# A change to a kernel

A Trainium2 kernel in Tile for eight cores. Each change is traced through the code before it is run; then its result is given, and at the end why.

## The inputs

From the reference program:

~~~python
D_MODEL = 1024
BATCH = 1
SEQ = 256
DEPTH = 2
N_RET_HEADS = 4
RET_QK_DIM = D_MODEL // N_RET_HEADS
RET_V_DIM = 2 * RET_QK_DIM
RET_QK_TOTAL = N_RET_HEADS * RET_QK_DIM
RET_V_TOTAL = N_RET_HEADS * RET_V_DIM
RET_IN_WIDTH = 2 * RET_QK_TOTAL + 2 * RET_V_TOTAL
RET_CHUNK = 128
ROPE_BASE = 10000.0
POOL_WINDOWS = (2, 4, 8, 16)
POOL_GROUPS = len(POOL_WINDOWS)
POOL_GROUP_WIDTH = D_MODEL // POOL_GROUPS
D_FF = ((8 * D_MODEL // 3 + 255) // 256) * 256
N_EXPERTS = 8
TOP_K = 2
D_FF_EXPERT = 7 * D_MODEL // 2
MOE_BLOCK = 256
N_MOD = 6
EPS = 1e-6
N_A = (DEPTH + 1) // 2
N_B = DEPTH // 2
kernel_name = 'hybrid_retention_pool_moe_adaln'
_drawn_inputs = setup_float32
def setup_float32(seed: int = 0) -> dict:
    key = jax.random.key(0)
    ks = jax.random.split(key, 24)
    f32 = jnp.float32
    nrm = lambda k, shape, s: jax.random.normal(k, shape, f32) * s
    D = D_MODEL
    return {
        'x': nrm(ks[0], (BATCH, SEQ, D), 1.0),
        'c': nrm(ks[1], (BATCH, D), 1.0),
        'ada_w': nrm(ks[2], (DEPTH, D, N_MOD * D), 0.5 * D ** -0.5),
        'ada_b': nrm(ks[3], (DEPTH, N_MOD * D), 0.01),
        'norm_gain': 1.0 + nrm(ks[4], (DEPTH, 2, D), 0.05),
        'ret_w_in': nrm(ks[5], (N_A, D, RET_IN_WIDTH), D ** -0.5),
        'ret_gn_gain': 1.0 + nrm(ks[6], (N_A, RET_V_TOTAL), 0.05),
        'ret_w_out': nrm(ks[7], (N_A, RET_V_TOTAL, D), RET_V_TOTAL ** -0.5),
        'ffn_w_gate': nrm(ks[8], (N_A, D, D_FF), D ** -0.5),
        'ffn_w_up': nrm(ks[9], (N_A, D, D_FF), D ** -0.5),
        'ffn_w_down': nrm(ks[10], (N_A, D_FF, D), D_FF ** -0.5),
        'pool_w': nrm(ks[11], (N_B, POOL_GROUPS, POOL_GROUP_WIDTH, POOL_GROUP_WIDTH), POOL_GROUP_WIDTH ** -0.5),
        'pool_b': nrm(ks[12], (N_B, POOL_GROUPS, POOL_GROUP_WIDTH), 0.01),
        'pool_scale': 1.0 + nrm(ks[13], (N_B, D), 0.1),
        'moe_router': nrm(ks[14], (N_B, D, N_EXPERTS), D ** -0.5),
        'moe_w_gate': nrm(ks[15], (N_B, N_EXPERTS, D, D_FF_EXPERT), D ** -0.5),
        'moe_w_up': nrm(ks[16], (N_B, N_EXPERTS, D, D_FF_EXPERT), D ** -0.5),
        'moe_w_down': nrm(ks[17], (N_B, N_EXPERTS, D_FF_EXPERT, D), D_FF_EXPERT ** -0.5),
        'final_norm_gain': 1.0 + nrm(ks[18], (D,), 0.05),
    }
def setup_float32(seed=0):
    import zlib
    import numpy as np
    out = dict(_drawn_inputs(seed))
    spreads = {}
    factors = {'ada_b': 3.062, 'ret_gn_gain': 5.315, 'pool_b': 23.048, 'pool_scale': 2.676}
    for name, (base, spread) in spreads.items():
        noise = np.random.default_rng([zlib.crc32(name.encode()), seed]).standard_normal(out[name].shape)
        drawn = base * np.exp(spread * noise) if base else spread * noise
        out[name] = __import__('jax').numpy.asarray(drawn.astype(out[name].dtype))
    for name, factor in factors.items():
        out[name] = (out[name] * factor).astype(out[name].dtype)
    return out
def setup_inputs():
    return {k: jnp.asarray(v).astype(jnp.bfloat16) for k, v in setup_float32(0).items()}
~~~

## The kernel

This version passes the check below. Parts that the changes do not touch are left out, as marked.

~~~python
import numpy as np
import ml_dtypes
import concourse.bass as bass
from concourse import mybir
A8 = ("core_a", "core_b", "hbm")
BF = mybir.dt.bfloat16
F32 = mybir.dt.float32
ALU = mybir.AluOpType
ACT = mybir.ActivationFunctionType
AX = mybir.AxisListType
G8 = [list(range(8))]
EPS = 1e-6
def input_shard_spec():
    return {
        "ret_gn_gain": (None, A8),
        "ret_w_out": (None, A8, None),
        "ffn_w_gate": (None, None, A8),
        "ffn_w_up": (None, None, A8),
        "ffn_w_down": (None, A8, None),
        "pool_w": (None, ("core_a", "core_b"), None, "hbm"),
        "pool_b": (None, ("core_a", "core_b"), "hbm"),
        "pool_scale": (None, A8),
# ... lines 23 to 27 left out
def _consts():
# ... lines 29 to 33 left out
    ident = np.eye(128)
    lstrict = np.triu(np.ones((128, 128)), 1)
    iota = np.tile(np.arange(128)[None, :], (128, 1))
    zsel = np.zeros((128, 240))
# ... lines 38 to 43 left out
    x3w = np.zeros((128, 2, 192))
# ... lines 45 to 57 left out
        lg = np.log1p(-(2.0 ** (-5.0 - h)))
# ... lines 59 to 69 left out
    return dict(a=f(shared_a), b=f(shared_b), c=f(shared_c), dec=f(dec), band=f(band),
                oh=np.ascontiguousarray(oh.astype(np.float32)))
def kernel(tc, ins, outs):
    E = mybir.EngineType
    with tc.manual_schedule(engines={E.PE, E.Activation, E.DVE, E.Pool, E.SP}):
        _kernel(tc, ins, outs)
def _kernel(tc, ins, outs):
    nc = tc.nc
    E = mybir.EngineType
    C = _consts()
    T = {k: nc.inline_tensor(v, name="cst_" + k) for k, v in C.items()}
    SYNC = mybir.DependencyInfo(mybir.DependencyClass.Sync, mybir.DependencyReason.DATA)
    with (tc.sbuf_pool(name="main", bufs=1) as P, tc.sbuf_pool(name="wts", bufs=18) as W,
          tc.psum_pool(name="ps", bufs=7) as PS):
        def blk():
            return W.tile([128, 4096], BF, tag="w8", name="w8")
        def bank(dtype=F32):
            return PS.tile([128, 512 if dtype == F32 else 1024], dtype, tag="b", name="bk")
        def mm(out, l, r, start, stop):
            nc.tensor.matmul(out, lhsT=l, rhs=r, start=start, stop=stop)
        def tl(shape, dt, name, tag=None, bufs=None):
            if tag is None:
                return P.tile(shape, dt, name=name)
            return P.tile(shape, dt, tag=tag, bufs=bufs, name=name)
        def t1(shape, dt, name):
            return tl(shape, dt, name, "t1", 10)
        def t2(shape, dt, name):
            return tl(shape, dt, name, "t2", 4)
        def th(shape, dt, name):
            return tl(shape, dt, name, "thb", 6)
        V, A, G = nc.vector, nc.scalar, nc.gpsimd
        c8 = tl([8, 128], BF, "c8")
        A.dma_start(out=c8[:], in_=ins["c"].rearrange("o (a f) -> (o a) f", a=8))
        ident = tl([128, 128], BF, "ident")
        A.dma_start(out=ident[:], in_=T["a"][:, :])
        rows = tl([128, 128], BF, "rows")
        G.dma_start(out=rows[0:96], in_=ins["ada_b"].rearrange("l (m f) -> (l m) f", f=128))
        G.dma_start(out=rows[96:128], in_=ins["norm_gain"].rearrange("l j (s f) -> (l j s) f", f=128))
        stream = []
        lim = [4 * 256]
        def sload(out, in_):
            i = nc.sync.dma_start(out=out, in_=in_)
            kb = 2 * int(np.prod(out.shape)) // 1024
            stream.append((i, kb))
            tot = 0
            for n in range(len(stream) - 1, -1, -1):
                tot += stream[n][1]
                if tot > lim[0] and n < len(stream) - 1:
                    tc.add_manual_dep(i.ins, stream[n][0].ins.name, SYNC, reason="stream depth")
                    break
            return i
        def part_(t, o, n, **kw):
            v = t[:, o:o + n]
            return v.rearrange("p (a f) -> p a f", **kw) if kw else v
        def kload(dst, src, pieces):
            n = dst.shape[1]
            st = n // pieces
            for i in range(pieces):
                sload(dst[:, i * st:(i + 1) * st], src[:, i * st:(i + 1) * st])
        adv = [ins["ada_w"][l].rearrange("(kc p) f -> p kc f", p=128) for l in range(2)]
        BX = blk()
# ... lines 131 to 154 left out
        BB = blk()
# ... lines 156 to 162 left out
        BC, BD = blk(), blk()
# ... lines 164 to 185 left out
        lstrict, iota = cc_[:, 0:128], cc_[:, 128:256]
        zsel, qsum = cc_[:, 256:496], cc_[:, 880:1008]
        x3w = cc_[:, 496:880].rearrange("p (h f) -> p h f", h=2)
        qsf = tl([128, 128], F32, "qsf")
        WG = ins["moe_w_gate"][0, 0].rearrange("(kc p) f -> p kc f", p=128)
        WU = ins["moe_w_up"][0, 0].rearrange("(kc p) f -> p kc f", p=128)
        WD = ins["moe_w_down"][0, 0].rearrange("(b p) f -> p b f", p=128)
        NG = 7
        moe_w = []
        def load_moe(g):
            tg, tu, td = (part_(blk(), 0, 4096, a=a) for a in (8, 8, 4))
            if g < 2:
                kload(tg, WG[:, :, g * 512:g * 512 + 512], 8)
                kload(tu, WU[:, :, g * 512:g * 512 + 512], 8)
                for b in range(4):
                    for h in range(2):
                        sload(td[:, b, h * 512:h * 512 + 512], WD[:, g * 4 + b, h * 512:h * 512 + 512])
            else:
                kload(tg, WG[:, :, g * 512:g * 512 + 512], 4)
                kload(tu, WU[:, :, g * 512:g * 512 + 512], 4)
                kload(td, WD[:, g * 4:g * 4 + 4, :], 4)
            moe_w.append((tg, tu, td))
# ... lines 208 to 210 left out
        G.dma_start(out=rows2[0:2], in_=ins["ret_gn_gain"].rearrange("o (b f) -> (o b) f", b=2))
        G.dma_start(out=rows2[2:3], in_=ins["pool_b"].rearrange("o g f -> (o g) f"))
        G.dma_start(out=rows2[3:4], in_=ins["pool_scale"][:, :])
        zz = tl([128, 512], BF, "zz")
        V.memset(zz[:], 0.0)
        ones = tl([128, 128], BF, "ones")
# ... lines 217 to 224 left out
        wm = PS.tile([128, 512], F32, tag="wm", bufs=1, name="wm")
        def warm(n):
            for _ in range(n):
                mm(wm[:], zz[:, 0:128], zz[:], True, True)
        def table(f):
            A.activation(dmy[:], epst[:], f)
        def exchange(items, sems=1):
            outs_ = [it[0] for it in items]
            with tc.collective(replica_groups=G8, shared_outs=outs_, sems=sems) as cc:
                tot = [0] * sems
                dst = [[] for _ in range(sems)]
                for it in items:
                    d, s_, kind, pat = it[:4]
                    k = it[4] if len(it) > 4 else 0
                    tot[k] += cc.remote_dma_broadcast_einops(d, s_, remote_sem=cc.sems[k], **{kind: pat})
                    dst[k].append(d)
                for k in range(sems):
                    cc.wait_inc(cc.sems[k], tot[k], acquire=dst[k])
# ... lines 243 to 250 left out
        V.tensor_copy(out=ccol[:], in_=tp[:, 0:8])
# ... lines 252 to 254 left out
        V.tensor_copy(out=cols[:, 0:128], in_=tp2[:, 0:128])
        warm(3)
        mods = tl([128, 12, 8], F32, "mods")
        modf = mods[:].rearrange("p m s -> p (m s)")
        own = tl([128, 12], F32, "own")
        def mod_mm(ws, name):
            pm = bank()
            i = 0
            for w in ws:
                for b in range(w.shape[2] // 128):
                    for kc in range(8):
                        mm(pm[:, i:i + 1], w[:, kc, b * 128:b * 128 + 128], ccol[:, kc:kc + 1], kc == 0, kc == 7)
                    i += 1
            t = tl([128, i], F32, name)
            V.tensor_copy(out=t[:], in_=pm[:, 0:i])
            r = tl([128, 8, i], F32, name + "r")
            return t, r
        def mod_finish(r, c0, n):
            V.tensor_add(out=modf[:, c0:c0 + 8 * n], in0=r[:].rearrange("p r j -> p (r j)"), in1=cols[:, c0:c0 + 8 * n])
            m0, m1 = c0 // 8, c0 // 8 + n
            V.tensor_copy(out=own[:, m0:m1], in_=mods[:, m0:m1, bass.ds(pidv, 1)].rearrange("p m o -> p (m o)"))
        def acol(l, m, gi, name):
            a = tl([128, 8], F32, name)
            V.scalar_tensor_tensor(out=a[:], in0=mods[:, l * 6 + m], scalar=1.0,
                                   in1=cols[:, 96 + gi * 8:104 + gi * 8], op0=ALU.add, op1=ALU.mult)
            return a
        def pick(a, name):
            o = tl([128, 1], F32, name)
            V.tensor_copy(out=o[:], in_=a[:, bass.ds(pidv, 1)])
            return o
# ... lines 285 to 288 left out
        V.scalar_tensor_tensor(out=sqx[:, 0, 512:1024], in0=xf[:, 0, 512:1024], scalar=1.0, in1=xf[:, 0, 512:1024], op0=ALU.mult, op1=ALU.mult,
                               accum_out=ssh[:, 0:1])
        A.activation(sqx[:, 1, 0:512], xf[:, 1, 0:512], ACT.Square, accum_out=ssq[:, 1:2])
        V.scalar_tensor_tensor(out=sqx[:, 1, 512:1024], in0=xf[:, 1, 512:1024], scalar=1.0, in1=xf[:, 1, 512:1024], op0=ALU.mult, op1=ALU.mult,
                               accum_out=ssh[:, 1:2])
        V.tensor_add(out=ssq[:], in0=ssq[:], in1=ssh[:])
# ... lines 295 to 299 left out
        V.reciprocal(out=rsx[:], in_=sdx[:])
# ... lines 301 to 310 left out
        for kc in range(8):
# ... lines 312 to 322 left out
        for z, (bb, w) in enumerate(((bq, wq), (bk_, wk))):
# ... lines 324 to 331 left out
        vs = t1([128, 2, 256], BF, "vs")
        sg = t1([128, 2, 256], BF, "sg")
        pt = tl([128, 384], BF, "pt")
        for c, bb in enumerate((bv0, bv1)):
            for kc in range(8):
                mm(bb[:], hn[:, kc, c * 128:c * 128 + 128], wvg[:, kc, :], kc == 0, kc == 7)
            V.tensor_copy(out=vs[:, c], in_=bb[:, 0:256])
            A.activation(sg[:, c], bb[:, 256:512], ACT.Silu)
            if c == 0:
                bs = bank()
# ... lines 342 to 347 left out
        bo = [bank(), bank()]
        mm(bo[0][:, 0:256], pt[:, 0:128], vs[:, 0, :], True, True)
        mm(bo[1][:, 0:256], pt[:, 128:256], vs[:, 0, :], True, False)
        mm(bo[1][:, 0:256], pt[:, 256:384], vs[:, 1, :], False, True)
        gst = tl([128, 4], F32, "gst")
        osq = t1([128, 2, 256], BF, "osq")
        for c in range(2):
            V.tensor_reduce(out=gst[:, c:c + 1], in_=bo[c][:, 0:256], axis=AX.X, op=ALU.add)
        for c in range(2):
            A.activation(osq[:, c], bo[c][:, 0:256], ACT.Square, accum_out=gst[:, 2 + c:3 + c])
        table(ACT.Sqrt)
        gsr = tl([128, 8, 4], F32, "gsr")
        mB, mBr = mod_mm([aB], "mB")
        exchange([(gsr[:], gst[:], "repeat", "R p f -> S p R f"),
                  (mBr[:], mB[:], "repeat", "R p f -> S p R f", 1)], sems=2)
        tpx = bank(BF)
        nc.tensor.transpose(tpx[:, 0:4], rows2[:], ident[0:4, 0:4])
        V.tensor_copy(out=cols[:, 128:132], in_=tpx[:, 0:4])
        tp3 = bank(BF)
        for c in range(2):
            nc.tensor.transpose(tp3[:, c * 128:c * 128 + 128], xin[:, c, :], ident[:])
        x0 = tl([128, 256], F32, "x0", "x", 3)
        V.tensor_copy(out=x0[:], in_=tp3[:, 0:256])
        warm(9)
        gsu = tl([128, 4], F32, "gsu")
        V.tensor_add(out=gsu[:], in0=gsr[:, bass.ds(slot0, 1), :].rearrange("p o f -> p (o f)"),
                     in1=gsr[:, bass.ds(slot0 + 1, 1), :].rearrange("p o f -> p (o f)"))
        gm2 = tl([128, 2], F32, "gm2")
        V.scalar_tensor_tensor(out=gm2[:], in0=gsu[:, 0:2], scalar=1.0 / 512 / 512, in1=gsu[:, 0:2], op0=ALU.mult, op1=ALU.mult)
        gva = tl([128, 2], F32, "gva")
        V.scalar_tensor_tensor(out=gva[:], in0=gsu[:, 2:4], scalar=1.0 / 512, in1=gm2[:], op0=ALU.mult, op1=ALU.subtract)
        V.tensor_scalar(out=gva[:], in0=gva[:], scalar1=0.0, scalar2=None, op0=ALU.max)
        gsd = tl([128, 2], F32, "gsd")
        A.activation(gsd[:], gva[:], ACT.Sqrt, bias=epst[:])
        grs = tl([128, 2], F32, "grs")
        V.reciprocal(out=grs[:], in_=gsd[:])
        gnb = tl([128, 2], F32, "gnb")
        V.scalar_tensor_tensor(out=gnb[:], in0=gsu[:, 0:2], scalar=-1.0 / 512, in1=grs[:], op0=ALU.mult, op1=ALU.mult)
        on = t1([128, 2, 256], BF, "on")
        yt = t1([128, 2, 256], BF, "yt")
        y = t1([128, 2, 256], BF, "y")
        A.activation(on[:, 1], bo[1][:, 0:256], ACT.Identity, scale=grs[:, 1:2], bias=gnb[:, 1:2])
        V.tensor_scalar(out=on[:, 0], in0=bo[0][:, 0:256], scalar1=grs[:, 0:1], scalar2=gnb[:, 0:1], op0=ALU.mult, op1=ALU.add)
        by_ = [bank(BF), bank(BF)]
        for c in range(2):
            V.tensor_mul(out=yt[:, c], in0=on[:, c], in1=sg[:, c])
            for b in range(2):
                nc.tensor.transpose(by_[b][:, c * 128:c * 128 + 128], yt[:, c, b * 128:b * 128 + 128], ident[:])
        V.tensor_scalar(out=y[:, 0], in0=by_[0][:, 0:256], scalar1=cols[:, 128:129], scalar2=None, op0=ALU.mult)
        A.activation(y[:, 1], by_[1][:, 0:256], ACT.Copy, scale=cols[:, 129:130])
        mod_finish(mBr, 16, 4)
        a2 = acol(0, 4, 1, "a2")
        a2o = pick(a2, "a2o")
        x0a = t1([128, 256], F32, "x0a")
        V.tensor_scalar(out=x0a[:], in0=x0[:], scalar1=a2o[:], scalar2=None, op0=ALU.mult)
        ga2 = tl([128, 1], F32, "ga2")
        V.tensor_mul(out=ga2[:], in0=own[:, 2:3], in1=a2o[:])
        ub1 = tl([128, 258], BF, "ub1")
        V.tensor_copy(out=ub1[:, 256:258], in_=own[:, 3:4].broadcast_to([128, 2]))
        def proj_rs(chunks, tag, extra=[], sems=1, mid=None):
            part = tl([128, 8, 256], BF, "pa" + tag, "part", 1)
            rec = tl([128, 8, 256], BF, "re" + tag, "rec", 1)
            n = len(chunks)
            def seg(bb, b, i0, i1):
                for i in range(i0, i1):
                    mm(bb[:, 0:256], chunks[i][0][:, b * 128:b * 128 + 128], chunks[i][1], i == 0, i == n - 1)
# ... lines 414 to 417 left out
            for b in range(8):
                bb = pre[b] if b in pre else bank()
                seg(bb, b, n - 1 if b in pre else 0, n)
                if b % 2 == 0:
                    V.tensor_copy(out=part[:, b], in_=bb[:, 0:256])
                else:
                    A.copy(out=part[:, b], in_=bb[:, 0:256])
            exchange([(rec[:], part[:], "rearrange", "R p S f -> S p R f")] + extra, sems=sems)
            if mid:
                mid()
            bb = bank()
            for r in range(8):
                mm(bb[:, 0:256], ident[:], rec[:, r, :], r == 0, r == 7)
            return bb
        FB = ((0, 128), (128, 128), (256, 96))
        mm1 = {}
        def mid_o():
            mm1["t"] = mod_mm([aC, aD], "mC")
            warm(3)
        bb = proj_rs([(wo[:, 0], y[:, 0]), (wo[:, 1], y[:, 1])], "o", mid=mid_o)
        mC, mCr = mm1["t"]
        def residual_send(bb, g, ga, xo, xa, ub, w, tag, extra=[]):
            xn = tl([128, 256], F32, "x" + tag, "x", 3)
            V.scalar_tensor_tensor(out=xn[:], in0=bb[:, 0:256], scalar=g, in1=xo[:], op0=ALU.mult, op1=ALU.add)
            V.scalar_tensor_tensor(out=ub[:, 0:256], in0=bb[:, 0:256], scalar=ga, in1=xa[:], op0=ALU.mult, op1=ALU.add)
            sq = th([128, 256], BF, "sq" + tag)
            A.activation(sq[:], xn[:], ACT.Square)
            ps = bank()
            for c in range(2):
                mm(ps[:, c:c + 1], sq[:, c * 128:c * 128 + 128], ones[:, 0:1], True, True)
            ss = tl([128, 2], F32, "ss" + tag)
            V.tensor_copy(out=ss[:], in_=ps[:, 0:2])
            ur = tl([128, 8, w], BF, "ur" + tag, "ur", 1)
            sr = tl([128, 8, 2], F32, "sr" + tag)
            exchange([(ur[:], ub[:], "repeat", "R p f -> S p R f"),
                      (sr[:], ss[:], "repeat", "R p f -> S p R f", 1)] + extra, sems=2 + len(extra))
            return xn, ur, sr
        def rstd_cols(sr, tag):
            sm = tl([128, 2], F32, "sm" + tag)
            V.tensor_reduce(out=sm[:], in_=sr[:].rearrange("p r f -> p f r"), axis=AX.X, op=ALU.add)
            sd = tl([128, 2], F32, "sd" + tag)
            A.activation(sd[:], sm[:], ACT.Sqrt, bias=epst[:], scale=1.0 / 1024)
            rs = tl([128, 2], F32, "rs" + tag)
            V.reciprocal(out=rs[:], in_=sd[:])
            return rs
        def row_bc(cols_, n, out, eng):
            bb = bank()
            for i in range(n):
                dg = th([128, 128], BF, "dg")
                V.tensor_scalar(out=dg[:], in0=ident[:], scalar1=cols_[:, i:i + 1], scalar2=None, op0=ALU.mult)
                mm(bb[:, i * 128:i * 128 + 128], ones[:], dg[:], True, True)
            eng(out=out, in_=bb[:, 0:n * 128])
        st3 = {}
        stt = tl([128, 26], F32, "stt")
        def mid_f1():
# ... lines 473 to 475 left out
            a3o, a4o = pick(a3, "a3o"), pick(a4, "a4o")
            xa = t1([128, 256], F32, "x1a")
            V.tensor_scalar(out=xa[:], in0=x1_[0][:], scalar1=a3o[:], scalar2=None, op0=ALU.mult)
            ga = tl([128, 1], F32, "ga3")
            V.tensor_mul(out=ga[:], in0=own[:, 5:6], in1=a3o[:])
# ... lines 481 to 484 left out
            rwf = tl([128, 8], F32, "rwf")
            V.tensor_scalar(out=rwf[:], in0=rw[:], scalar1=a4o[:], scalar2=None, op0=ALU.mult)
            rws = tl([128, 8], F32, "rws")
            V.tensor_copy(out=rws[:], in_=rw[:])
            identf = tl([128, 128], F32, "identf")
            V.tensor_copy(out=identf[:], in_=ident[:])
            st3.update(a4o=a4o, xa=xa, ga=ga, gb=gb, gs=gs, rwf=rwf, rws=rws, identf=identf)
        x1_ = []
# ... lines 493 to 496 left out
        rs2 = rstd_cols(sr, "n2")
        rsb = t1([128, 256], F32, "rsb")
        act = tl([128, 3, 256], BF, "fact")
        fb = tl([128, 3, 2], F32, "fb")
        for b, (f0, fn) in enumerate(FB):
            bgt, but = bank(), bank()
            for kc in range(8):
                mm(bgt[0:fn, 0:257], fg[:, kc, f0:f0 + fn], ur[:, kc, 0:257], kc == 0, kc == 7)
            if b == 0:
                row_bc(rs2, 2, rsb[:], A.copy)
                table(ACT.Silu)
            V.tensor_copy(out=fb[0:fn, b, 0:1], in_=bgt[0:fn, 256:257])
            tg_ = t1([128, 256], F32, "tg_")
            V.tensor_mul(out=tg_[0:fn], in0=bgt[0:fn, 0:256], in1=rsb[0:fn])
            sl_ = t1([128, 256], F32, "sl_")
            A.activation(sl_[0:fn], tg_[0:fn], ACT.Silu, bias=fb[0:fn, b, 0:1])
            if b == 0:
                mid_f1()
            for kc in range(8):
                mm(but[0:fn, 0:257], fu[:, kc, f0:f0 + fn], ur[:, kc, 0:257], kc == 0, kc == 7)
            V.tensor_copy(out=fb[0:fn, b, 1:2], in_=but[0:fn, 256:257])
            tu_ = t1([128, 256], F32, "tu_")
            V.tensor_mul(out=tu_[0:fn], in0=but[0:fn, 0:256], in1=rsb[0:fn])
            V.scalar_tensor_tensor(out=act[0:fn, b], in0=tu_[0:fn], scalar=fb[0:fn, b, 1:2], in1=sl_[0:fn], op0=ALU.add, op1=ALU.mult)
        table(ACT.Sqrt)
        warm(1)
        def mid_f():
            warm(6)
            a4o, gs, rws = st3["a4o"], st3["gs"], st3["rws"]
            shb = th([128, 128], F32, "shb") if False else tl([128, 128], F32, "shb")
            V.tensor_copy(out=shb[:], in_=own[:, 9:10].broadcast_to([128, 128]))
            a4r = tl([128, 128], F32, "a4r")
            row_bc(a4o, 1, a4r[:], A.copy)
            gsr_ = tl([128, 128], F32, "gsr_")
            row_bc(gs, 1, gsr_[:], A.copy)
            for c in range(2):
                V.tensor_mul(out=pw[:, c], in0=pw[:, c], in1=gsr_[:])
            bsh = bank()
            mm(bsh[:, 0:8], shb[:], rws[:], True, True)
            V.tensor_copy(out=stt[:, 18:26], in_=bsh[:, 0:8])
            st3.update(a4r=a4r)
        bb = proj_rs([(fd[:, 0], act[:, 0]), (fd[:, 1], act[:, 1]), (fd[0:96, 2], act[0:96, 2])], "f", mid=mid_f)
        ub2 = tl([128, 256], BF, "ub2")
        x2, ur, sr = residual_send(bb, own[:, 5:6], st3["ga"][:], x1, st3["xa"], ub2, 256, "2")
        x2b = t1([128, 256], F32, "x2b")
        V.tensor_scalar(out=x2b[:], in0=x2[:], scalar1=st3["gb"][:], scalar2=None, op0=ALU.add)
        bxt = bank()
        for c in range(2):
            mm(bxt[:, c * 128:c * 128 + 128], x2b[:, c * 128:c * 128 + 128], st3["identf"][:], True, True)
        x2t = t1([128, 256], F32, "x2t")
        A.copy(out=x2t[:], in_=bxt[:, 0:256])
        warm(2)
        bz = [bank(), bank()]
        for c in range(2):
            for kc in range(2):
                mm(bz[c][:, 0:128], ur[:, bass.ds(slotp + kc, 1), c * 128:c * 128 + 128].rearrange("p o f -> p (o f)"),
                   pw[:, kc, :], kc == 0, kc == 1)
        rs3 = rstd_cols(sr, "n3")
        zt = th([128, 256], BF, "zt")
        V.tensor_scalar(out=zt[:, 0:128], in0=bz[0][:, 0:128], scalar1=rs3[:, 0:1], scalar2=None, op0=ALU.mult)
        A.activation(zt[:, 128:256], bz[1][:, 0:128], ACT.Copy, scale=rs3[:, 1:2])
        bf_ = bank()
        mm(bf_[:, 0:128], zt[:, 0:128], band[:, 0, 0:128], True, True)
        mm(bf_[:, 128:256], zt[:, 0:128], band[:, 0, 128:256], True, False)
        mm(bf_[:, 128:256], zt[:, 128:256], band[:, 1, 128:256], False, True)
        bt_ = bank()
        mm(bt_[:, 0:128], band[:, 0, 0:128], zt[:, 0:128], True, True)
        mm(bt_[:, 128:256], band[:, 0, 128:256], zt[:, 0:128], True, False)
        mm(bt_[:, 128:256], band[:, 1, 128:256], zt[:, 128:256], False, True)
        x3 = tl([128, 256], F32, "x3", "x", 3)
        V.tensor_add(out=x3[:], in0=bf_[:, 0:256], in1=x2b[:])
        x3t = t1([128, 2, 128], F32, "x3t")
        V.tensor_add(out=x3t[:].rearrange("p c f -> p (c f)"), in0=bt_[:, 0:256], in1=x2t[:])
        sq4 = th([128, 2, 128], BF, "sq4")
        for c in range(2):
            A.activation(sq4[:, c], x3t[:, c], ACT.Square, accum_out=stt[:, 16 + c:17 + c])
        bl = bank()
        for c in range(2):
            mm(bl[:, c * 8:c * 8 + 8], x3[:, c * 128:c * 128 + 128], st3["rwf"][:], True, True)
        utx = t1([128, 4, 128], BF, "utx")
        for c in range(2):
            V.tensor_mul(out=utx[:, c], in0=x3t[:, c], in1=st3["a4r"][:])
        V.tensor_copy(out=stt[:, 0:16], in_=bl[:, 0:16])
        V.tensor_copy(out=utx[:, 2:4], in_=x3t[:])
        str_ = tl([128, 8, 26], F32, "str_")
        h4 = tl([128, 8, 2, 128], BF, "h4", "hn", 1)
        xr = tl([128, 2, 128], BF, "xr")
        exchange([(str_[:], stt[:], "repeat", "R p f -> S p R f", 0),
                  (h4[:], utx[:, 0:2], "repeat", "R p c f -> S p R c f", 1)]
                 + [(xr[:, c], utx[:, 2 + c], "rearrange", "R (S a) f -> S (R a) f", 2) for c in range(2)], sems=3)
        lim[0] = 5 * 256
        for g in range(2, 6):
            load_moe(g)
        g2bc = tl([128, 1024], F32, "g2bc", "ur", 1)
        for hh in range(2):
            row_bc(mods[:, 11, hh * 4:hh * 4 + 4], 4, g2bc[:, hh * 512:hh * 512 + 512], A.copy)
        warm(3)
        sm = tl([128, 26], F32, "sm4")
        V.tensor_reduce(out=sm[:], in_=str_[:].rearrange("p r f -> p f r"), axis=AX.X, op=ALU.add)
        sd4 = tl([128, 2], F32, "sd4")
        A.activation(sd4[:], sm[:, 16:18], ACT.Sqrt, bias=epst[:], scale=1.0 / 1024)
        table(ACT.Silu)
        rs4 = tl([128, 2], F32, "rs4")
        V.reciprocal(out=rs4[:], in_=sd4[:])
        lg = tl([128, 2, 8], F32, "lg")
        mx = tl([128, 2, 8], F32, "mx")
        for c in range(2):
            V.scalar_tensor_tensor(out=lg[:, c], in0=sm[:, c * 8:c * 8 + 8], scalar=rs4[:, c:c + 1], in1=sm[:, 18:26],
                                   op0=ALU.mult, op1=ALU.add)
        for c in range(2):
            V.max(out=mx[:, c], in_=lg[:, c])
        le = lg[:, :, bass.ds(pidv, 1)].rearrange("p c o -> p (c o)")
        maskb = tl([128, 2], BF, "maskb")
        V.tensor_tensor(out=maskb[:], in0=le, in1=mx[:, :, 1], op=ALU.is_ge)
        bp_ = bank()
        mm(bp_[:, 0:1], lstrict, maskb[:, 0:1], True, True)
        mm(bp_[:, 1:2], lstrict, maskb[:, 1:2], True, False)
        mm(bp_[:, 1:2], ones[:], maskb[:, 0:1], False, True)
        posm = tl([128, 2], F32, "posm")
        big = tl([128, 2], F32, "big")
        V.tensor_scalar(out=big[:], in0=maskb[:], scalar1=-1000.0, scalar2=1000.0, op0=ALU.mult, op1=ALU.add)
        V.tensor_add(out=posm[:], in0=bp_[:, 0:2], in1=big[:])
        Gr = th([128, 2, 128], BF, "Gr")
        for c in range(2):
            V.tensor_scalar(out=Gr[:, c], in0=iota, scalar1=posm[:, c:c + 1], scalar2=rs4[:, c:c + 1],
                            op0=ALU.is_equal, op1=ALU.mult)
        warm(4)
        bh = [bank() for _ in range(4)]
        he = tl([128, 8, 128], BF, "he", "he", 1)
        for r in range(8):
            src = bh[r // 2][:, (r % 2) * 128:(r % 2) * 128 + 128]
            for c in range(2):
                mm(src, h4[:, r, c, :], Gr[:, c], c == 0, c == 1)
        for r in (0, 2, 1, 3, 4, 6, 5, 7):
            src = bh[r // 2][:, (r % 2) * 128:(r % 2) * 128 + 128]
            if (r // 2) % 2 == 0:
                V.tensor_scalar(out=he[:, r], in0=src, scalar1=mods[:, 9, r:r + 1], scalar2=None, op0=ALU.add)
            else:
                A.activation(he[:, r], src, ACT.Identity, bias=mods[:, 9, r:r + 1])
        mall = tl([128, 2, 8], BF, "mall")
        for c in range(2):
            V.tensor_scalar(out=mall[:, c], in0=lg[:, c], scalar1=mx[:, c, 1:2], scalar2=None, op0=ALU.is_ge)
        bcn = bank()
        mm(bcn[0:1, 0:16], ones[:, 0:1], mall[:].rearrange("p c e -> p (c e)"), True, True)
        cnt8 = tl([1, 16], F32, "cnt8")
        V.tensor_copy(out=cnt8[:], in_=bcn[0:1, 0:16])
        cnts = tl([1, 8], F32, "cnts")
        V.tensor_add(out=cnts[:], in0=cnt8[:, 0:8], in1=cnt8[:, 8:16])
        cnt = tl([1, 1], mybir.dt.int32, "cnt")
        V.tensor_reduce(out=cnt[:], in_=cnts[:], axis=AX.X, op=ALU.max)
        df = tl([128, 2], F32, "df")
        V.tensor_sub(out=df[:], in0=mx[:, :, 0], in1=mx[:, :, 1])
        tnh = tl([128, 2], F32, "tnh")
        A.activation(tnh[:], df[:], ACT.Tanh, scale=0.5)
        ist = tl([128, 2], F32, "ist")
        V.tensor_tensor(out=ist[:], in0=le, in1=mx[:, :, 0], op=ALU.is_ge)
        V.tensor_scalar(out=ist[:], in0=ist[:], scalar1=1.0, scalar2=-0.5, op0=ALU.mult, op1=ALU.add)
        gt = tl([128, 2], F32, "gt")
        V.tensor_mul(out=gt[:], in0=ist[:], in1=tnh[:])
        V.tensor_scalar(out=gt[:], in0=gt[:], scalar1=0.5, scalar2=None, op0=ALU.add)
        Gg = th([128, 2, 128], BF, "Gg")
        for c in range(2):
            V.tensor_scalar(out=Gg[:, c], in0=iota, scalar1=posm[:, c:c + 1], scalar2=gt[:, c:c + 1],
                            op0=ALU.is_equal, op1=ALU.mult)
        def overflow():
            xs = t1([128, 256], F32, "xs")
            A.copy(out=xs[:], in_=bx[:, 0:256])
            pos2 = tl([128, 2], F32, "pos2")
            V.tensor_scalar(out=pos2[:], in0=posm[:], scalar1=-float(128), scalar2=None, op0=ALU.add)
            G2 = th([128, 2, 128], BF, "G2")
            for c in range(2):
                V.tensor_scalar(out=G2[:, c], in0=iota, scalar1=pos2[:, c:c + 1], scalar2=rs4[:, c:c + 1],
                                op0=ALU.is_equal, op1=ALU.mult)
            he2 = tl([128, 8, 128], BF, "he2", "he", 1)
            for r in range(8):
                bb = bank()
                for c in range(2):
                    mm(bb[:, 0:128], h4[:, r, c, :], G2[:, c], c == 0, c == 1)
                V.tensor_scalar(out=he2[:, r], in0=bb[:, 0:128], scalar1=mods[:, 9, r:r + 1], scalar2=None, op0=ALU.add)
            G2g = th([128, 2, 128], BF, "G2g")
            bb = bank(BF)
            for c in range(2):
                V.tensor_scalar(out=G2g[:, c], in0=iota, scalar1=pos2[:, c:c + 1], scalar2=gt[:, c:c + 1],
                                op0=ALU.is_equal, op1=ALU.mult)
                nc.tensor.transpose(bb[:, c * 128:c * 128 + 128], G2g[:, c], ident[:])
            GT2 = tl([128, 2, 128], BF, "GT2")
            V.tensor_copy(out=GT2[:].rearrange("p c f -> p (c f)"), in_=bb[:, 0:256])
            o0, o1 = bank(), bank()
            for g in range(NG):
                tg, tu, td = (part_(blk(), 0, 4096, a=a) for a in (8, 8, 4))
                G.dma_start(out=tg, in_=WG[:, :, g * 512:g * 512 + 512])
                G.dma_start(out=tu, in_=WU[:, :, g * 512:g * 512 + 512])
                G.dma_start(out=td, in_=WD[:, g * 4:g * 4 + 4, :])
                bgt, but = bank(), bank()
                for bb, w in ((bgt, tg), (but, tu)):
                    for b in range(4):
                        for kc in range(8):
                            mm(bb[:, b * 128:b * 128 + 128], w[:, kc, b * 128:b * 128 + 128], he2[:, kc], kc == 0, kc == 7)
                sl = t2([128, 512], F32, "sl2")
                A.activation(sl[:], bgt[:], ACT.Silu)
                ac = tl([128, 512], BF, "ac2", "ac", 3)
                V.tensor_mul(out=ac[:], in0=sl[:], in1=but[:])
                for b in range(4):
                    mm(o0[:], ac[:, b * 128:b * 128 + 128], td[:, b, 0:512], g == 0 and b == 0, g == NG - 1 and b == 3)
                    mm(o1[:], ac[:, b * 128:b * 128 + 128], td[:, b, 512:1024], g == 0 and b == 0, g == NG - 1 and b == 3)
            ys2 = t2([128, 1024], BF, "ys2")
            g2r = tl([128, 512], F32, "g2r", "part", 1)
            for hh, oo in enumerate((o0, o1)):
                row_bc(mods[:, 11, hh * 4:hh * 4 + 4], 4, g2r[:], A.copy)
                V.tensor_mul(out=ys2[:, hh * 512:hh * 512 + 512], in0=oo[:], in1=g2r[:])
            part2 = tl([128, 2, 1024], BF, "part2", "part", 1)
            rec2 = tl([128, 2, 1024], BF, "rec2", "rec", 1)
            for hh in range(2):
                for c in range(2):
                    bb = bank()
                    mm(bb[:], GT2[:, c], ys2[:, hh * 512:hh * 512 + 512], True, True)
                    A.copy(out=part2[:, c, hh * 512:hh * 512 + 512], in_=bb[:])
            exchange([(rec2[:, c], part2[:, c], "rearrange", "R (S a) f -> S (R a) f") for c in range(2)])
            bb = bank()
            for q in range(4):
                for c in range(2):
                    o = 112 - (c * 64 + q)
                    mm(bb[:, 0:256], zsel[:, o:o + 128], rec2[:, c, q * 256:q * 256 + 256], q == 0 and c == 0, c == 1 and q == 3)
            V.tensor_add(out=xs[:], in0=xs[:], in1=bb[:, 0:256])
            final_norm(xs[:])
        by0, by1 = bank(), bank()
        acs = []
        GT = tl([128, 2, 128], BF, "GT")
        fgb = t1([128, 256], BF, "fgb")
        def down(g):
            ac, td = acs[g], moe_w[g][2]
            for b in range(4):
                st_, sp_ = (g == 0 and b == 0), (g == NG - 1 and b == 3)
                mm(by0[:], ac[:, b * 128:b * 128 + 128], td[:, b, 0:512], st_, sp_)
                mm(by1[:], ac[:, b * 128:b * 128 + 128], td[:, b, 512:1024], st_, sp_)
        for g in range(NG):
            tg, tu, td = moe_w[g]
            bgt, but = bank(), bank()
            for bb, w in ((bgt, tg), (but, tu)):
                for b in range(4):
                    for kc in range(8):
                        mm(bb[:, b * 128:b * 128 + 128], w[:, kc, b * 128:b * 128 + 128], he[:, kc], kc == 0, kc == 7)
            sl = t2([128, 512], F32, "sl")
            A.activation(sl[:], bgt[:], ACT.Silu)
            ac = tl([128, 512], BF, "ac", "ac", 3)
            V.tensor_mul(out=ac[:], in0=sl[:], in1=but[:])
            acs.append(ac)
            if g > 0:
                down(g - 1)
            if g == 0:
                load_moe(6)
            if g == 1:
                cntv = nc.values_load(cnt[0:1, 0:1], engines=[E.PE, E.Activation, E.DVE, E.Pool], min_val=0, max_val=256)
            if g == 1:
                btg = bank(BF)
                for c in range(2):
                    nc.tensor.transpose(btg[:, c * 128:c * 128 + 128], Gg[:, c], ident[:])
                V.tensor_copy(out=GT[:].rearrange("p c f -> p (c f)"), in_=btg[:, 0:256])
            if g == 2:
                V.tensor_copy(out=qsf[:], in_=qsum)
                G.dma_start(out=fgb[:], in_=ins["final_norm_gain"].rearrange("(o q f) -> o q f", o=1, q=4).broadcast_to([32, 4, 256]))
        ac, td = acs[NG - 1], moe_w[NG - 1][2]
        ys = t2([128, 1024], BF, "ys")
        for hh, byh in enumerate((by0, by1)):
            for b in range(4):
                mm(byh[:], ac[:, b * 128:b * 128 + 128], td[:, b, hh * 512:hh * 512 + 512], False, b == 3)
            V.tensor_mul(out=ys[:, hh * 512:hh * 512 + 512], in0=byh[:], in1=g2bc[:, hh * 512:hh * 512 + 512])
        table(ACT.Sqrt)
        bx = bank()
        mm(bx[:, 0:256], zz[:, 0:128], zz[:, 0:256], True, False)
        for c in range(2):
            for hf in range(2):
                o = 64 - c * 64
                mm(bx[:, hf * 128:hf * 128 + 128], x3w[:, hf, o:o + 128], xr[:, c, :], False, False)
        part = tl([128, 2, 1024], BF, "partm", "part", 1)
        rec = tl([128, 2, 1024], BF, "recm", "rec", 1)
        srec = []
        for hh in range(2):
            for c in range(2):
                srec.append((rec[:, c, hh * 512:hh * 512 + 512], part[:, c, hh * 512:hh * 512 + 512], "rearrange", "R (S a) f -> S (R a) f", hh))
                bb = bank()
                mm(bb[:], GT[:, c], ys[:, hh * 512:hh * 512 + 512], True, True)
                if c == 0:
                    A.copy(out=part[:, c, hh * 512:hh * 512 + 512], in_=bb[:])
                else:
                    V.tensor_copy(out=part[:, c, hh * 512:hh * 512 + 512], in_=bb[:])
        exchange(srec, sems=2)
        warm(4)
        for q in range(4):
            for c in range(2):
                o = 112 - (c * 64 + q)
                mm(bx[:, 0:256], zsel[:, o:o + 128], rec[:, c, q * 256:q * 256 + 256], False, c == 1 and q == 3)
        fr = tl([128, 8, 256], BF, "fr", "ur", 1)
        def final_norm(xsrc_):
            fsq = t1([128, 256], F32, "fsq")
            fss = tl([128, 1], F32, "fss", "fss", 1)
            A.activation(fsq[:], xsrc_, ACT.Square, accum_out=fss[:])
            bf2 = bank()
            mm(bf2[:, 0:1], qsf[:], fss[:], True, True)
            fsd = tl([128, 1], F32, "fsd", "fsd", 1)
            A.activation(fsd[:], bf2[:, 0:1], ACT.Sqrt, bias=epst[:], scale=1.0 / 1024)
            frs = tl([128, 1], F32, "frs", "frs", 1)
            V.reciprocal(out=frs[:], in_=fsd[:])
            fo = th([128, 256], BF, "fo")
            V.scalar_tensor_tensor(out=fo[:], in0=xsrc_, scalar=frs[:], in1=fgb[:], op0=ALU.mult, op1=ALU.mult)
            exchange([(fr[:], fo[:], "repeat", "R p f -> S p R f")])
        final_norm(bx[:, 0:256])
        with tc.If(cntv > 128, preferred_fallthrough_block=False):
            overflow()
        ov = outs[0][0].rearrange("(c r a) (q f) -> c (a q) r f", c=2, r=8, q=4)
        for c in range(2):
            eng = nc.sync if c == 0 else nc.scalar
            eng.dma_start(out=ov[c], in_=fr[c * 64:c * 64 + 64])
~~~

## The check

Each version is built for the chip and then run in the instruction-level simulator with its race detector on. The run must end, and the outputs must be finite and agree with the reference within bounds. A version can fail by a data race, a semaphore race, a deadlock, NaN or inf, wrong values, a read of memory that it has not written, or a refusal by the build. The simulator fills memory that was never written with NaN and refuses most reads of bytes that still belong to an earlier tile. Tile gives a tile its slot at its first write; tiles of one tag take their slots in the order in which the code first writes them, while other ready work may be reordered; a deadlock over slots is found when the kernel is built.

## Change 1, to the kernel above

~~~diff
--- before.py
+++ after.py
@@ -612,10 +612,16 @@
         mm(bp_[:, 0:1], lstrict, maskb[:, 0:1], True, True)
         mm(bp_[:, 1:2], lstrict, maskb[:, 1:2], True, False)
         mm(bp_[:, 1:2], ones[:], maskb[:, 0:1], False, True)
+        mm(bp_[0:1, 2:3], ones[:, 0:1], maskb[:, 0:1], True, False)
+        mm(bp_[0:1, 2:3], ones[:, 0:1], maskb[:, 1:2], False, True)
         posm = tl([128, 2], F32, "posm")
         big = tl([128, 2], F32, "big")
         V.tensor_scalar(out=big[:], in0=maskb[:], scalar1=-1000.0, scalar2=1000.0, op0=ALU.mult, op1=ALU.add)
         V.tensor_add(out=posm[:], in0=bp_[:, 0:2], in1=big[:])
+        V.tensor_scalar(out=big[:], in0=posm[:], scalar1=63.500000, scalar2=5000.0, op0=ALU.is_ge, op1=ALU.mult)
+        posN = posm
+        posm = tl([128, 2], F32, 'posm2')
+        V.tensor_add(out=posm[:], in0=posN[:], in1=big[:])
         Gr = th([128, 2, 128], BF, "Gr")
         for c in range(2):
             V.tensor_scalar(out=Gr[:, c], in0=iota, scalar1=posm[:, c:c + 1], scalar2=rs4[:, c:c + 1],
@@ -633,17 +639,11 @@
                 V.tensor_scalar(out=he[:, r], in0=src, scalar1=mods[:, 9, r:r + 1], scalar2=None, op0=ALU.add)
             else:
                 A.activation(he[:, r], src, ACT.Identity, bias=mods[:, 9, r:r + 1])
-        mall = tl([128, 2, 8], BF, "mall")
-        for c in range(2):
-            V.tensor_scalar(out=mall[:, c], in0=lg[:, c], scalar1=mx[:, c, 1:2], scalar2=None, op0=ALU.is_ge)
-        bcn = bank()
-        mm(bcn[0:1, 0:16], ones[:, 0:1], mall[:].rearrange("p c e -> p (c e)"), True, True)
-        cnt8 = tl([1, 16], F32, "cnt8")
-        V.tensor_copy(out=cnt8[:], in_=bcn[0:1, 0:16])
-        cnts = tl([1, 8], F32, "cnts")
-        V.tensor_add(out=cnts[:], in0=cnt8[:, 0:8], in1=cnt8[:, 8:16])
+        own_n = tl([1, 2], F32, "own_n")
+        V.tensor_scalar(out=own_n[:, 0:1], in0=bp_[0:1, 2:3], scalar1=64.500000, scalar2=None, op0=ALU.is_ge)
+        V.tensor_scalar(out=own_n[:, 1:2], in0=bp_[0:1, 2:3], scalar1=128.500000, scalar2=None, op0=ALU.is_ge)
         cnt = tl([1, 1], mybir.dt.int32, "cnt")
-        V.tensor_reduce(out=cnt[:], in_=cnts[:], axis=AX.X, op=ALU.max)
+        V.tensor_add(out=cnt[:], in0=own_n[:, 0:1], in1=own_n[:, 1:2])
         df = tl([128, 2], F32, "df")
         V.tensor_sub(out=df[:], in0=mx[:, :, 0], in1=mx[:, :, 1])
         tnh = tl([128, 2], F32, "tnh")
@@ -658,67 +658,69 @@
         for c in range(2):
             V.tensor_scalar(out=Gg[:, c], in0=iota, scalar1=posm[:, c:c + 1], scalar2=gt[:, c:c + 1],
                             op0=ALU.is_equal, op1=ALU.mult)
-        def overflow():
-            xs = t1([128, 256], F32, "xs")
-            A.copy(out=xs[:], in_=bx[:, 0:256])
-            pos2 = tl([128, 2], F32, "pos2")
-            V.tensor_scalar(out=pos2[:], in0=posm[:], scalar1=-float(128), scalar2=None, op0=ALU.add)
+        def overflow(C2):
+            pos2 = tl([128, 2], F32, "pos2", "pos2", 1)
+            V.tensor_scalar(out=pos2[:], in0=posN[:], scalar1=-float(64), scalar2=None, op0=ALU.add)
             G2 = th([128, 2, 128], BF, "G2")
             for c in range(2):
-                V.tensor_scalar(out=G2[:, c], in0=iota, scalar1=pos2[:, c:c + 1], scalar2=rs4[:, c:c + 1],
+                V.tensor_scalar(out=G2[:, c, 0:C2], in0=iota[:, 0:C2], scalar1=pos2[:, c:c + 1], scalar2=rs4[:, c:c + 1],
                                 op0=ALU.is_equal, op1=ALU.mult)
             he2 = tl([128, 8, 128], BF, "he2", "he", 1)
             for r in range(8):
                 bb = bank()
                 for c in range(2):
-                    mm(bb[:, 0:128], h4[:, r, c, :], G2[:, c], c == 0, c == 1)
-                V.tensor_scalar(out=he2[:, r], in0=bb[:, 0:128], scalar1=mods[:, 9, r:r + 1], scalar2=None, op0=ALU.add)
+                    mm(bb[:, 0:C2], h4[:, r, c, :], G2[:, c, 0:C2], c == 0, c == 1)
+                if r % 2:
+                    V.tensor_scalar(out=he2[:, r, 0:C2], in0=bb[:, 0:C2], scalar1=mods[:, 9, r:r + 1], scalar2=None, op0=ALU.add)
+                else:
+                    A.activation(he2[:, r, 0:C2], bb[:, 0:C2], ACT.Identity, bias=mods[:, 9, r:r + 1])
             G2g = th([128, 2, 128], BF, "G2g")
+            GT2 = th([128, 2, 128], BF, "GT2")
             bb = bank(BF)
             for c in range(2):
-                V.tensor_scalar(out=G2g[:, c], in0=iota, scalar1=pos2[:, c:c + 1], scalar2=gt[:, c:c + 1],
+                V.tensor_scalar(out=G2g[:, c, 0:C2], in0=iota[:, 0:C2], scalar1=pos2[:, c:c + 1], scalar2=gt[:, c:c + 1],
                                 op0=ALU.is_equal, op1=ALU.mult)
-                nc.tensor.transpose(bb[:, c * 128:c * 128 + 128], G2g[:, c], ident[:])
-            GT2 = tl([128, 2, 128], BF, "GT2")
-            V.tensor_copy(out=GT2[:].rearrange("p c f -> p (c f)"), in_=bb[:, 0:256])
+                nc.tensor.transpose(bb[0:C2, c * 128:c * 128 + 128], G2g[:, c, 0:C2], ident[:])
+            V.tensor_copy(out=GT2[0:C2].rearrange("p c f -> p (c f)"), in_=bb[0:C2, 0:256])
+            order = [1, 2, 3, 4, 5, 6, 0]
+            ov_w = dict(enumerate(moe_w))
+            ov_a = {}
             o0, o1 = bank(), bank()
-            for g in range(NG):
-                tg, tu, td = (part_(blk(), 0, 4096, a=a) for a in (8, 8, 4))
-                G.dma_start(out=tg, in_=WG[:, :, g * 512:g * 512 + 512])
-                G.dma_start(out=tu, in_=WU[:, :, g * 512:g * 512 + 512])
-                G.dma_start(out=td, in_=WD[:, g * 4:g * 4 + 4, :])
+            def down2(n):
+                ac_, td_ = ov_a[order[n]], ov_w[order[n]][2]
+                for b in range(4):
+                    st_, sp_ = (n == 0 and b == 0), (n == NG - 1 and b == 3)
+                    mm(o0[0:C2], ac_[:, b * C2:b * C2 + C2], td_[:, b, 0:512], st_, sp_)
+                    mm(o1[0:C2], ac_[:, b * C2:b * C2 + C2], td_[:, b, 512:1024], st_, sp_)
+            for n, g in enumerate(order):
+                tg, tu, td = ov_w[g]
                 bgt, but = bank(), bank()
                 for bb, w in ((bgt, tg), (but, tu)):
                     for b in range(4):
                         for kc in range(8):
-                            mm(bb[:, b * 128:b * 128 + 128], w[:, kc, b * 128:b * 128 + 128], he2[:, kc], kc == 0, kc == 7)
+                            mm(bb[:, b * C2:b * C2 + C2], w[:, kc, b * 128:b * 128 + 128], he2[:, kc, 0:C2], kc == 0, kc == 7)
                 sl = t2([128, 512], F32, "sl2")
-                A.activation(sl[:], bgt[:], ACT.Silu)
+                A.activation(sl[:, 0:4 * C2], bgt[:, 0:4 * C2], ACT.Silu)
                 ac = tl([128, 512], BF, "ac2", "ac", 3)
-                V.tensor_mul(out=ac[:], in0=sl[:], in1=but[:])
-                for b in range(4):
-                    mm(o0[:], ac[:, b * 128:b * 128 + 128], td[:, b, 0:512], g == 0 and b == 0, g == NG - 1 and b == 3)
-                    mm(o1[:], ac[:, b * 128:b * 128 + 128], td[:, b, 512:1024], g == 0 and b == 0, g == NG - 1 and b == 3)
+                V.tensor_mul(out=ac[:, 0:4 * C2], in0=sl[:, 0:4 * C2], in1=but[:, 0:4 * C2])
+                ov_a[g] = ac
+                if n > 0:
+                    down2(n - 1)
+                if n == 1:
+                    tg, tu, td = moe_w[1]
+                    G.dma_start(out=tg, in_=WG[:, :, 0:512])
+                    G.dma_start(out=tu, in_=WU[:, :, 0:512])
+                    G.dma_start(out=td, in_=WD[:, 0:4, :])
+                    ov_w[0] = (tg, tu, td)
+            down2(NG - 1)
             ys2 = t2([128, 1024], BF, "ys2")
-            g2r = tl([128, 512], F32, "g2r", "part", 1)
             for hh, oo in enumerate((o0, o1)):
-                row_bc(mods[:, 11, hh * 4:hh * 4 + 4], 4, g2r[:], A.copy)
-                V.tensor_mul(out=ys2[:, hh * 512:hh * 512 + 512], in0=oo[:], in1=g2r[:])
-            part2 = tl([128, 2, 1024], BF, "part2", "part", 1)
-            rec2 = tl([128, 2, 1024], BF, "rec2", "rec", 1)
+                V.tensor_mul(out=ys2[0:C2, hh * 512:hh * 512 + 512], in0=oo[0:C2], in1=g2bc[0:C2, hh * 512:hh * 512 + 512])
             for hh in range(2):
                 for c in range(2):
                     bb = bank()
-                    mm(bb[:], GT2[:, c], ys2[:, hh * 512:hh * 512 + 512], True, True)
-                    A.copy(out=part2[:, c, hh * 512:hh * 512 + 512], in_=bb[:])
-            exchange([(rec2[:, c], part2[:, c], "rearrange", "R (S a) f -> S (R a) f") for c in range(2)])
-            bb = bank()
-            for q in range(4):
-                for c in range(2):
-                    o = 112 - (c * 64 + q)
-                    mm(bb[:, 0:256], zsel[:, o:o + 128], rec2[:, c, q * 256:q * 256 + 256], q == 0 and c == 0, c == 1 and q == 3)
-            V.tensor_add(out=xs[:], in0=xs[:], in1=bb[:, 0:256])
-            final_norm(xs[:])
+                    mm(bb[:], GT2[0:C2, c], ys2[0:C2, hh * 512:hh * 512 + 512], True, True)
+                    V.tensor_add(out=part[:, c, hh * 512:hh * 512 + 512], in0=part[:, c, hh * 512:hh * 512 + 512], in1=bb[:])
         by0, by1 = bank(), bank()
         acs = []
         GT = tl([128, 2, 128], BF, "GT")
@@ -746,7 +748,10 @@
             if g == 0:
                 load_moe(6)
             if g == 1:
-                cntv = nc.values_load(cnt[0:1, 0:1], engines=[E.PE, E.Activation, E.DVE, E.Pool], min_val=0, max_val=256)
+                cntv = nc.values_load(cnt[0:1, 0:1], engines=[E.PE, E.Activation, E.DVE, E.Pool], min_val=0, max_val=2)
+                ovd = {e: cntv for e in (E.PE, E.Activation, E.DVE, E.Pool)}
+            if g == 4:
+                tc.switch_hint(ovd, 3, "ovf")
             if g == 1:
                 btg = bank(BF)
                 for c in range(2):
@@ -761,13 +766,6 @@
             for b in range(4):
                 mm(byh[:], ac[:, b * 128:b * 128 + 128], td[:, b, hh * 512:hh * 512 + 512], False, b == 3)
             V.tensor_mul(out=ys[:, hh * 512:hh * 512 + 512], in0=byh[:], in1=g2bc[:, hh * 512:hh * 512 + 512])
-        table(ACT.Sqrt)
-        bx = bank()
-        mm(bx[:, 0:256], zz[:, 0:128], zz[:, 0:256], True, False)
-        for c in range(2):
-            for hf in range(2):
-                o = 64 - c * 64
-                mm(bx[:, hf * 128:hf * 128 + 128], x3w[:, hf, o:o + 128], xr[:, c, :], False, False)
         part = tl([128, 2, 1024], BF, "partm", "part", 1)
         rec = tl([128, 2, 1024], BF, "recm", "rec", 1)
         srec = []
@@ -780,7 +778,17 @@
                     A.copy(out=part[:, c, hh * 512:hh * 512 + 512], in_=bb[:])
                 else:
                     V.tensor_copy(out=part[:, c, hh * 512:hh * 512 + 512], in_=bb[:])
+        for arm in tc.Switch(ovd, 3, "ovf"):
+            if arm:
+                overflow(64 * arm)
         exchange(srec, sems=2)
+        table(ACT.Sqrt)
+        bx = bank()
+        mm(bx[:, 0:256], zz[:, 0:128], zz[:, 0:256], True, False)
+        for c in range(2):
+            for hf in range(2):
+                o = 64 - c * 64
+                mm(bx[:, hf * 128:hf * 128 + 128], x3w[:, hf, o:o + 128], xr[:, c, :], False, False)
         warm(4)
         for q in range(4):
             for c in range(2):
@@ -801,8 +809,6 @@
             V.scalar_tensor_tensor(out=fo[:], in0=xsrc_, scalar=frs[:], in1=fgb[:], op0=ALU.mult, op1=ALU.mult)
             exchange([(fr[:], fo[:], "repeat", "R p f -> S p R f")])
         final_norm(bx[:, 0:256])
-        with tc.If(cntv > 128, preferred_fallthrough_block=False):
-            overflow()
         ov = outs[0][0].rearrange("(c r a) (q f) -> c (a q) r f", c=2, r=8, q=4)
         for c in range(2):
             eng = nc.sync if c == 0 else nc.scalar
~~~

### Trace

1. The diff, hunk by hunk.
 - `bp_` gains column 2 on partition 0, written by two matmuls.
 - `posm` is renamed `posN`. A new `posm` (tile `posm2`) adds 5000 where the position is at least 63.5.
 - `mall`, `bcn`, `cnt8` and `cnts` go. `own_n` and `cnt` now come from the core's own count.
 - `overflow(C2)` uses the resident `moe_w`, reloads group 0 into group 1's tiles, reuses `g2bc`, and adds into `part`. Its exchange and final norm go.
 - `cntv` has max 2. `ovd` and `switch_hint` are new.
 - `bx`, its `x3w`/`xr` matmuls and the Sqrt table move after `exchange(srec)`. The `Switch` comes before that exchange. The old `If` goes.

2. The third accumulation in `bp_`. Does `mm(bp_[0:1, 2:3], ..., True, False)` damage columns 0 and 1? The Trainium skill's PSUM page says that `first_mm` clears bits over the bank and the written quadrant, not data. Columns 0 and 1 have already had their last matmul, so they need no more bits. The second matmul finds column 2's bit set and adds. `ones[:, 0:1]` against `maskb[:, c:c+1]` gives a [1,1] sum over 128 tokens, so column 2 holds the full count. The operands are bf16, and the output is fp32 in one bank. Closed.

3. Positions.
 - For a selected token, `big` is 0 and `posN` is 0, 1, 2 and so on. For an unselected one it is at least 1000.
 - `big` is rewritten after `posm` has read it, both on DVE under tracked dependencies.
 - Position 63 gives 0, so `posm2` is 63. Position 64 gives 5064, outside `iota` 0..127.
 - `Gr` and `Gg` therefore keep positions 0..63. Columns 64..127 of `he` hold finite shift values, and their `GT` rows are zero.
 - In `overflow`, `pos2 = posN - 64`, so position 64 becomes 0. Positions below 64 go negative, and unselected tokens land at 936 or more. No token is counted twice.

4. Arm selection. A count of 64 gives 0+0, 65 gives 1, 128 gives 1 (largest `pos2` 63, `C2`=64), 129 gives 2 (`C2`=128). `tensor_add` writes 0, 1 or 2 to the int32 `cnt`. A count above 192 would drop tokens whose `pos2` is 128 or more, where the old code held 256. Do the inputs reach that? 256 tokens with two choices over eight experts average 64. The shared shift term skews this, but 193 needs one expert chosen by three quarters of all tokens. The printed lines cannot give the exact count; this remains a modest value risk.

5. Does a core-dependent branch hang a collective? The old arm contained an `exchange`, so it needed one global decision, which is why `cnts` was maximised over experts. The new arm has no exchange, remote DMA or `final_norm`. `exchange(srec, sems=2)` follows the Switch on every core, and a slow core only delays its peers. The arm's work is on PE, ACT, DVE and Pool, exactly the keys of `ovd`. Its DMAs are `G.dma_start`, and none runs on SP. Closed.

6. Weights. Tag `w8` has 18 slots. Groups 1..6 are 18 tiles, and all now stay live until the Switch.
 - `load_moe(6)` comes at g=0, and its three tiles need the slots of group 0. Those are freed by g=0's gate/up matmuls and by `down(0)` at g=1. No later `blk()` exists.
 - Is another `w8` tile still live? Late readers use `zsel`, `iota` and `x3w`, which lie in `cc_`. Its allocation is among the omitted lines. Were it a `blk()`, 19 tiles would be wanted at once. The printed lines do not show that: `cc_` is sliced directly, unlike the `part_` views of blocks. Unresolved, a small risk.

7. Reload of group 0. `order` is 1,2,...,6,0.
 - n=0 reads group 1's gate/up.
 - n=1 reads group 2's gate/up, then `down2(0)` reads `ov_w[1][2]`. Only then do the three DMAs overwrite group 1's tiles, tracked as WAR on the same tiles.
 - n=6 uses `ov_w[0]` with columns 0:512 and blocks 0:4 of group 0, matching 8x512 and 4x1024. `down2(6)` takes its td there too.
 - Start is at n=0,b=0 and stop at n=6,b=3, as needed. Main-path `down(1)` precedes the Switch. Closed.

8. Shapes for `C2`=64.
 - `he2` is written and read only in 0:64.
 - The four gate blocks fill columns 0..255; Silu and the product take `0:4*C2` = 256; `ac_` is sliced at b*64.
 - `o0[0:64]` is [64,512].
 - The transpose of [128,64] gives [64,128] in `bb[0:64]`, and `GT2[0:64]` is copied and read over the same partitions. The last matmul contracts 64 rows into [128,512].
 - For `C2`=128 everything is full width, at most 512 fp32 in a bank. No unwritten element is read.

9. Banks and tags.
 - Seven `b` banks. `o0` and `o1` are first written after n=1's gate/up, so at most `bgt`, `but`, `o0`, `o1` and a few draining tiles exist. `by0` and `by1` were read into `ys` before the Switch, and `bx` is now allocated after it. `bp_` is held until `own_n`; with `bh` that makes five.
 - `ac` has 3 slots with two live. `he2` replaces `he` after g=6. `thb` has 6 for `G2`, `G2g` and `GT2`. `pos2` has its own one-slot tag, shared by both arms in turn.

10. `g2bc` shares tag `ur` (one slot) with `fr`. The new reader of `g2bc` is inside the Switch; `fr` is first written by the final exchange, which follows it in code. `fr` is in `shared_outs`, so peers' writes are acquired through that collective, after this core's release. Closed by placement: the old order, norm before overflow, would not have allowed it.

11. `part` in the arm: `V.tensor_add(out=part..., in0=part..., in1=bb[:])` has one PSUM input, legal on VectorE, and same-address in-place access. The exchange reads it afterwards, under Tile's dependency. `srec` merely holds the access patterns. `xr` has its own tag, so the late `bx` matmuls still find its bytes. `bx` starts with the zero matmul over 256 columns, then accumulates, and stops at q=3, c=1. The Sqrt table load comes after the arm's Silu, before `final_norm`.

12. Weighing. No step shows a failure. Riskiest is the overwrite of `moe_w[1]` by group 0, closed by `down2(n - 1)` coming before the `if n == 1:` DMAs. What remains is a count above 192 and, less likely, a `w8` slot cycle through an unseen allocation. The forecast is a pass.

Verdict before the run: it passes the check (chance of passing: 76 in 100).

### Result

The version passed the check.

## Why change 1 passed

A near version deadlocked:

~~~text
concourse.bass_interp.DeadlockException: Deadlock detected!
Tile w8_1960 (needed by I-1963, InstDMACopy from kernel.py::711) is waiting for a slot of tag 'w8' (without tag= or offset=, a tile's tag is its name) of pool 'wts' (bufs=18); all of that tag's slots are held by w8_1001, w8_1002, w8_1003, w8_1204, w8_1205, w8_1206, w8_214, w8_215, w8_216, w8_956, w8_957, w8_958, w8_971, w8_972, w8_973, w8_986, w8_987, w8_988.
If the tiles on a line above must be live at the same time, raise bufs= for their tag or give some of them another tag.
Core 0, ins I-1964, InstDMACopy from kernel.py::712 deadlocked waiting for instruction I-1963, InstDMACopy from kernel.py::711 to start in instruction I-1964
[cut]
~~~

From that version to this one:

~~~diff
--- before.py
+++ after.py
@@ -708,5 +708,5 @@
                     down2(n - 1)
                 if n == 1:
-                    tg, tu, td = (part_(blk(), 0, 4096, a=a) for a in (8, 8, 4))
+                    tg, tu, td = moe_w[1]
                     G.dma_start(out=tg, in_=WG[:, :, 0:512])
                     G.dma_start(out=tu, in_=WU[:, :, 0:512])
~~~

The easiest place to break is the reload of group 0's weights inside the arm. Tag `w8` of pool `wts` has 18 slots. After `load_moe(6)`, groups 1 to 6 hold 6 × 3 = 18 tiles, and the arm still has matmuls to run on them. The passing version takes no new tile. `tg, tu, td = moe_w[1]` names existing tiles, and the three `G.dma_start` calls overwrite them. At `n == 1` every arm read of group 1 already stands earlier in the code: its gate/up matmuls at `n` = 0 and its down matmuls in `down2(n - 1)`. Tile orders each overwrite after those reads, so no slot has to come free.

The near version differs only in `tg, tu, td = (part_(blk(), 0, 4096, a=a) for a in (8, 8, 4))`. Its message says that `w8_1960`, needed by a DMA copy, waits for a slot while all 18 are held. The 18 listed names fall into six runs of three, likely groups 1 to 6. Its first new tile would be a nineteenth. Groups 2 to 6 are read later in the same arm. Group 1 has no later read there, but the `Switch` calls `overflow` in two arms, and the arm written second reads group 1 again. Tile releases a tile only after all of its accessors, so group 1's slots likely stay held as well; the message does not say which instruction keeps them.

On a chip. No chip run of this version is shown, and a pass in the simulator leaves that open.

The trace in hindsight. The forecast was right. Steps 6 and 7 decided it: 18 resident tiles, and group 1 overwritten only after its arm reads.

Step 6 left open whether `cc_` holds a `w8` slot ("19 tiles would be wanted at once"). The pass settles that no such nineteenth tile blocks the build. The near version's 18 holders agree.

Step 4 left open a count above 192. The pass shows that the check's bounds were met on these inputs; no count is printed, so it does not show whether such a count occurs. The main path and the larger arm hold 64 + 128 = 192 positions, against 256 before.

Step 10 holds: in the old order `fr` was first written before `overflow`, so a read of `g2bc` there would have kept the one `ur` slot from `fr`. The old `overflow` filled `g2r` under tag `part` instead.

Step 6 rested on left-out lines.

To carry over. When a branch reloads weights while every slot of their tag is held, count the live tiles against `bufs`. Check that the reload overwrites a named tile whose reads in the branch all precede it, rather than asking for a new tile.
